# A change to a kernel

A Trainium2 kernel in Tile. Each change is traced through the code before it is run; then its result is given, and at the end why.

## The inputs

From the reference program:

~~~python
D_MODEL = 2048
BATCH = 1
SEQ = 512
DEPTH = 2
HEAD_DIM = 128
N_HEADS_NA = 6
N_HEADS_DIL = 6
N_HEADS_MEM = 4
W_NA = N_HEADS_NA * HEAD_DIM
W_DIL = N_HEADS_DIL * HEAD_DIM
W_MEM = N_HEADS_MEM * HEAD_DIM
MIX_WIDTH = W_NA + W_DIL + W_MEM
IN_SPLITS = (W_NA,) * 4 + (W_DIL,) * 4 + (W_MEM,) * 2
IN_COLS = sum(IN_SPLITS)
N_MEM = 256
GRID_W = 64
NA_WIN_ROWS = 8
NA_WIN_COLS = 16
NA_QCOL_BLOCK = 16
NA_KCOL_BLOCK = 32
DIL_CONFIGS = ((128, 1), (512, 4), (2048, 16))
ROPE_THETA = 10000.0
EPS = 1e-6
NEG = -1e30
SCALE = HEAD_DIM ** -0.5
kernel_name = "hybrid_natten_dilated_memory_encoder"
_drawn_inputs = setup_inputs
def setup_inputs(seed: int = 0) -> dict:
    key = jax.random.key(seed)
    ks = jax.random.split(key, 10)
    f32 = jnp.float32
    x = jax.random.normal(ks[0], (BATCH, SEQ, D_MODEL), f32)
    mem = jax.random.normal(ks[1], (BATCH, N_MEM, D_MODEL), f32)
    norm_g = 1.0 + 0.02 * jax.random.normal(ks[2], (DEPTH, D_MODEL), f32)
    w_in = jax.random.normal(ks[3], (DEPTH, D_MODEL, IN_COLS), f32) * D_MODEL ** -0.5
    na_rpb = 0.02 * jax.random.normal(ks[4], (DEPTH, N_HEADS_NA, 2 * NA_WIN_ROWS - 1, 2 * NA_WIN_COLS - 1), f32)
    mem_norm_g = 1.0 + 0.02 * jax.random.normal(ks[5], (D_MODEL,), f32)
    w_mem_kv = jax.random.normal(ks[6], (DEPTH, D_MODEL, 2 * W_MEM), f32) * D_MODEL ** -0.5
    w_out = jax.random.normal(ks[7], (DEPTH, MIX_WIDTH, D_MODEL), f32) * MIX_WIDTH ** -0.5
    final_g = 1.0 + 0.02 * jax.random.normal(ks[8], (D_MODEL,), f32)
    return {"x": x, "mem": mem, "norm_g": norm_g, "w_in": w_in, "na_rpb": na_rpb,
            "mem_norm_g": mem_norm_g, "w_mem_kv": w_mem_kv, "w_out": w_out, "final_g": final_g}
def setup_inputs(seed=0):
    import zlib
    import numpy as np
    out = dict(_drawn_inputs(seed))
    spreads = {}
    factors = {'norm_g': 8.0, 'na_rpb': 8.0, 'mem_norm_g': 8.0, 'final_g': 2.864}
    for name, (base, spread) in spreads.items():
        noise = np.random.default_rng([zlib.crc32(name.encode()), seed]).standard_normal(out[name].shape)
        drawn = base * np.exp(spread * noise) if base else spread * noise
        out[name] = __import__('jax').numpy.asarray(drawn.astype(out[name].dtype))
    for name, factor in factors.items():
        out[name] = (out[name] * factor).astype(out[name].dtype)
    return out
~~~

## The kernel

This version passes the check below.

~~~python
import math
from contextlib import ExitStack
import concourse.bass as bass
import concourse.tile as tile
from concourse import mybir
from concourse.masks import make_identity
from concourse._compat import with_exitstack
F32 = mybir.dt.float32
F32R = mybir.dt.float32r
I32 = mybir.dt.int32
BF16 = mybir.dt.bfloat16
AF = mybir.ActivationFunctionType
ALU = mybir.AluOpType
AX = mybir.AxisListType
PSUM = bass.MemoryType.PSUM
DRAM = bass.MemoryType.DRAM
P = 128
T = 512
D = 2048
KO = D // P
NL = 2
H_NA, H_DL, H_M = 6, 6, 4
NMEM = 256
SCALE = P ** -0.5
EPS = 1e-6
NEG = -1e30
W_HALF = 1024
AHEAD = 3
W_BUFS = 4
U_BUFS = 62
LAST = 2
NA_TIMES = (5.0, 1.3, 2.5)
DIL_TIMES = (7.0, 1.3, 3.0)
MEM_TIMES = (4.0, 0.7, 3.0)
FIRST_LOADS = (1, 3, 2, 2, 2, 2, 2, 2)
SEQ = (
    [("v", 0)]
    + [(s, h) for h in range(2) for s in ("naq", "nak")]
    + [("mk", h) for h in range(H_M)]
    + [("mv", 0)]
    + [("mq", h) for h in range(H_M)]
    + [(s, h) for h in range(2, 4) for s in ("naq", "nak")]
    + [("v", 1)]
    + [(s, h) for h in range(4, 6) for s in ("naq", "nak")]
    + [(s, h) for h in range(2) for s in ("dlq", "dlk")]
    + [("v", 2)]
    + [(s, h) for h in range(2, 6) for s in ("dlq", "dlk")]
    + [("g", j) for j in range(16)]
    + [("o", j) for j in range(16)]
)
MIX = [("m", h) for h in range(H_M)] + [("na", h) for h in range(H_NA)] + [("dl", h) for h in range(H_DL)]
NA_KB = [(0, 2), (0, 3), (1, 4), (2, 4)]
NA_OFF = [384, 0, 0, 640]
@with_exitstack
def hybrid_kernel(ctx: ExitStack, tc: tile.TileContext, xT, memT, gains, rpbw, wts, cs_tab, dil_tab, na_tab, outT):
    nc = tc.nc
    cpool = ctx.enter_context(tc.tile_pool(name="cpool", bufs=1))
    sb = ctx.enter_context(tc.tile_pool(name="sb", bufs=2))
    ps = ctx.enter_context(tc.tile_pool(name="ps", bufs=1, space=PSUM))
    dpool = ctx.enter_context(tc.tile_pool(name="dpool", bufs=1, space=DRAM))
    uid = [0]
    def nm(s):
        uid[0] += 1
        return f"{s}_{uid[0]}"
    def f32t(tag, bufs, n=T):
        return sb.tile([P, n], F32, tag=tag, bufs=bufs, name=nm(tag))
    def f32rt(tag, bufs, n=T):
        return sb.tile([P, n], F32R, tag=tag, bufs=bufs, name=nm(tag))
    def u32():
        return f32t("u", U_BUFS)
    def u32r():
        return f32rt("u", U_BUFS)
    def tmp(n=T):
        return sb.tile([P, T], F32, tag="tmp", bufs=4, name=nm("tmp"))[:, :n]
    def acc_bank():
        return ps.tile([P, T], F32, tag="acc", bufs=4, name=nm("acc"))
    def sc_bank():
        return ps.tile([P, T], F32, tag="sc", bufs=3, name=nm("sc"))
    def stat():
        return sb.tile([P, 1], F32, tag="stat", bufs=24, name=nm("stat"))
    ident = cpool.tile([P, P], F32, tag="ident", name="ident")
    make_identity(nc, ident)
    ones = cpool.tile([P, P], F32, tag="ones", name="ones")
    nc.gpsimd.memset(ones, 1.0)
    g_sb = cpool.tile([P, 4 * KO], F32, tag="g_sb", name="g_sb")
    nc.sync.dma_start(out=g_sb, in_=gains)
    dil_sb = cpool.tile([P, 7 * P], F32, tag="dil_sb", name="dil_sb")
    namask = cpool.tile([P, 7 * P], F32, tag="namask", name="namask")
    rope_c = cpool.tile([P, T], F32, tag="rope_c", name="rope_c")
    rope_s = cpool.tile([P, T], F32, tag="rope_s", name="rope_s")
    rstd = cpool.tile([P, T], F32, tag="rstd", name="rstd")
    rstd_tok = cpool.tile([P, 4], F32, tag="rstd_tok", name="rstd_tok")
    rstd_m = cpool.tile([P, NMEM], F32, tag="rstd_m", name="rstd_m")
    rstd_mtok = cpool.tile([P, 2], F32, tag="rstd_mtok", name="rstd_mtok")
    ssq = cpool.tile([P, T], F32, tag="ssq", name="ssq")
    xs = dpool.tile([KO, P, T], F32, tag="xs", name="xs")
    stream = []
    for layer in range(NL):
        at = 0
        for key in SEQ:
            tiles = 4 if key[0] in ("v", "mv") else 1
            if layer + 1 < NL or key not in [("o", j) for j in range(KO - LAST, KO)]:
                stream += [(layer, key, at + i // 2, i % 2) for i in range(2 * tiles)]
            at += tiles
    ready = []
    used = [0]
    first_loads = []
    def load_half(layer, at, half, pieces=1):
        raw, hi, lo = f32t("wr", W_BUFS, W_HALF), f32rt("wh", W_BUFS, W_HALF), f32rt("wl", W_BUFS, W_HALF)
        n = W_HALF // pieces
        for c in range(0, W_HALF, n):
            nc.sync.dma_start(out=raw[:, c:c + n], in_=wts[layer, at, :, half * W_HALF + c:half * W_HALF + c + n])
            split(raw[:, c:c + n], hi[:, c:c + n], lo[:, c:c + n])
        return hi, lo
    def next_half(layer, key):
        n = used[0]
        assert stream[n][:2] == (layer, key)
        while len(ready) < min(n + 1 + AHEAD, len(stream)):
            m = len(ready)
            if m < len(FIRST_LOADS):
                for _ in range(FIRST_LOADS[m]):
                    first_loads.pop(0)()
            ready.append(load_half(stream[m][0], stream[m][2], stream[m][3], 2 if m == 0 else 1))
        used[0] += 1
        w, ready[n] = ready[n], None
        return w
    def split(x, hi, lo):
        nc.scalar.copy(hi, x)
        nc.vector.tensor_tensor(lo, x, hi.bitcast(F32), ALU.subtract)
        return hi, lo
    def split_scaled(x, g, hi, lo):
        nc.scalar.activation(hi, x, AF.Copy, scale=g)
        nc.vector.scalar_tensor_tensor(lo, x, g, hi.bitcast(F32), ALU.mult, ALU.subtract)
        return hi, lo
    clock = [0.0]
    steps = []
    def pump():
        while steps and steps[0][0] <= clock[0]:
            steps.pop(0)[1]()
    def flush():
        while steps:
            steps.pop(0)[1]()
    def mm3(out, a, b, start, stop):
        nc.tensor.matmul(out, lhsT=a[0], rhs=b[0], start=start, stop=False)
        nc.tensor.matmul(out, lhsT=a[0], rhs=b[1], start=False, stop=False)
        nc.tensor.matmul(out, lhsT=a[1], rhs=b[0], start=False, stop=stop)
        clock[0] += 3 * out.shape[-1] / 2400.0
    def gemm_t(l, key, act, n=T):
        acc = acc_bank()
        for half in range(2):
            hi, lo = next_half(l, key)
            for k8 in range(8):
                ko = half * 8 + k8
                sl = slice(k8 * P, (k8 + 1) * P)
                mm3(acc[:, :n], (hi[:, sl], lo[:, sl]), act[ko], ko == 0, ko == KO - 1)
                pump()
        return acc
    def gemm_v(l, key, act, ntok, hook=None):
        accs = [acc_bank() for _ in range(ntok)]
        for q in range(8):
            hi, lo = next_half(l, key)
            if hook is not None:
                hook(q)
            for t in range(ntok):
                ts = slice(t * P, (t + 1) * P)
                for kk in range(2):
                    ko = 2 * q + kk
                    sl = slice(kk * 512, (kk + 1) * 512)
                    mm3(accs[t], (act[ko][0][:, ts], act[ko][1][:, ts]), (hi[:, sl], lo[:, sl]),
                        ko == 0, ko == KO - 1)
                    pump()
        return accs
    def add_square(src, first, n=T, acc=None):
        acc = ssq if acc is None else acc
        if first:
            nc.scalar.activation(acc[:, :n], src, AF.Square)
        else:
            sq = tmp(n)
            nc.scalar.activation(sq, src, AF.Square)
            nc.vector.tensor_tensor(acc[:, :n], acc[:, :n], sq, ALU.add)
    def rsqrt(out, src_ps, n):
        a = sb.tile([P, 4], F32, tag="rs", bufs=4, name=nm("rs"))[:, :n]
        nc.vector.tensor_scalar(a, src_ps, 1.0 / D, EPS, ALU.mult, ALU.add)
        u = sb.tile([P, 4], F32, tag="rs", bufs=4, name=nm("rs"))[:, :n]
        nc.vector.tensor_single_scalar(u.bitcast(I32), a.bitcast(I32), 1, op=ALU.logical_shift_right)
        nc.vector.tensor_scalar(out.bitcast(I32), u.bitcast(I32), -1.0, 1597463007.0, ALU.mult, ALU.add)
        for _ in range(3):
            nc.vector.tensor_tensor(u, out, out, ALU.mult)
            nc.vector.scalar_tensor_tensor(u, u, -0.5, a, ALU.mult, ALU.mult)
            nc.vector.scalar_tensor_tensor(out, u, 1.5, out, ALU.add, ALU.mult)
    def rms_scales(bc, tok, n, *accs):
        nt = n // P
        pt = sc_bank()
        for t in range(nt):
            for i, acc in enumerate(accs):
                nc.tensor.matmul(pt[:, t:t + 1], lhsT=acc[:, t * P:(t + 1) * P], rhs=ones[:, 0:1],
                                 start=i == 0, stop=i == len(accs) - 1)
        rsqrt(tok, pt[:, :nt], nt)
        pb = sc_bank()
        for t in range(nt):
            dg = sb.tile([P, P], F32, tag="dg", bufs=2, name=nm("dg"))
            nc.vector.tensor_scalar(dg, ident, tok[:, t:t + 1], None, ALU.mult)
            nc.tensor.matmul(pb[:, t * P:(t + 1) * P], lhsT=ones, rhs=dg, start=True, stop=True)
        if bc is not None:
            nc.scalar.copy(bc, pb[:, :n])
        return pb
    def attend(q, score, v, order, first, gap, wait):
        out = u32()
        probs, pts, bank = {}, {}, []
        def scores(qt):
            probs[qt] = score(qt)
        def transposes(n):
            tr = sc_bank()
            qs = order[n][1]
            w = len(qs) * P
            for i, (qt, col) in enumerate(qs):
                nc.tensor.transpose(tr[:, i * P:(i + 1) * P], probs[qt][:, col:col + P], ident)
            clock[0] += len(qs) * 0.107
            pts[n] = split(tr[:, :w], f32rt("pth", 2)[:, :w], f32rt("ptl", 2)[:, :w])
        def values(n):
            kt, qs = order[n]
            if n == 0:
                bank.append(ps.tile([P, T], F32, tag="pv", bufs=1, name=nm("pv")))
            c0 = qs[0][0] * P
            mm3(bank[0][:, c0:c0 + len(qs) * P], v[kt], pts.pop(n), n == 0, n == len(order) - 1)
            if n == len(order) - 1:
                nc.scalar.copy(out, bank[0])
        at = clock[0] + first
        for qt in range(4):
            steps.append((at, lambda qt=qt: scores(qt)))
            at += gap
        at += wait
        for n in range(len(order) + 1):
            if n < len(order):
                steps.append((at, lambda n=n: transposes(n)))
            if n > 0:
                steps.append((at, lambda n=n - 1: values(n)))
            at += 2 * gap
        steps.sort(key=lambda s: s[0])
        return out
    def softmax(s, w, neg_max, scale, src):
        l = stat()
        nc.scalar.activation(s[:, :w], src, AF.Exp, bias=neg_max, scale=scale, accum_out=l)
        r = stat()
        nc.vector.reciprocal(r, l)
        nc.vector.tensor_scalar(s[:, :w], s[:, :w], r, None, ALU.mult)
        return s
    def biased_scores(q, k, qt, k0, k1, bias):
        w = k1 - k0
        sc = sc_bank()
        qs = slice(qt * P, (qt + 1) * P)
        mm3(sc[:, :w], (q[0][:, qs], q[1][:, qs]), (k[0][:, k0:k1], k[1][:, k0:k1]), True, True)
        s = f32t("p", 4)
        neg_max = stat()
        nc.vector.tensor_tensor_reduce(out=s[:, :w], in0=sc[:, :w], in1=bias, scale=-1.0, scalar=3e38,
                                       op0=ALU.add, op1=ALU.min, accum_out=neg_max)
        return softmax(s, w, neg_max, -1.0, s[:, :w])
    def na_head(l, h, q, k, v):
        e = sb.tile([P, 384], F32, tag="e", bufs=2, name=nm("e"))
        nc.sync.dma_start(out=e, in_=rpbw[l, h])
        nab = sb.tile([P, 7 * P], F32, tag="nab", bufs=1, name=nm("nab"))
        ev = e.rearrange("p (r u c) -> p u r c", r=8, u=3)
        def score(cb):
            if cb == 0:
                for off, b0, nb in ((0, 0, 3), (384, 1, 2), (640, 0, 2)):
                    o = nab[:, off:off + nb * P].rearrange("p (u r c) -> p u r c", u=nb, r=8)
                    m = namask[:, off:off + nb * P].rearrange("p (u r c) -> p u r c", u=nb, r=8)
                    nc.gpsimd.tensor_tensor(o, ev[:, b0:b0 + nb], m, ALU.add)
            k0, k1 = NA_KB[cb]
            w = (k1 - k0) * P
            return biased_scores(q, k, cb, k0 * P, k1 * P, nab[:, NA_OFF[cb]:NA_OFF[cb] + w])
        order = []
        for kt in (0, 3, 1, 2):
            order.append((kt, [(cb, (kt - NA_KB[cb][0]) * P) for cb in range(4) if NA_KB[cb][0] <= kt < NA_KB[cb][1]]))
        return attend(q, score, v, order, *NA_TIMES)
    def dil_head(q, k, v):
        def score(qt):
            return biased_scores(q, k, qt, 0, T, dil_sb[:, (3 - qt) * P:(7 - qt) * P])
        return attend(q, score, v, [(kt, [(qt, kt * P) for qt in range(4)]) for kt in range(4)], *DIL_TIMES)
    def mem_head(q, mk, v):
        def score(qt):
            sc = sc_bank()
            qs = slice(qt * P, (qt + 1) * P)
            mm3(sc[:, :NMEM], (q[0][:, qs], q[1][:, qs]), mk, True, True)
            neg_max = stat()
            nc.vector.tensor_reduce(neg_max, sc[:, :NMEM], AX.X, ALU.max, negate=True)
            return softmax(f32t("p", 4), NMEM, neg_max, 1.0, sc[:, :NMEM])
        return attend(q, score, v, [(kt, [(qt, kt * P) for qt in range(4)]) for kt in range(2)], *MEM_TIMES)
    def act_tile(l, ko, x):
        return split_scaled(x, g_sb[:, l * KO + ko:l * KO + ko + 1], u32r(), u32r())
    xraw = []
    def load_x():
        x = f32t("p", 4)
        nc.sync.dma_start(out=x, in_=xT[len(xraw)])
        xraw.append(x)
    first_loads += [load_x] * KO
    act = []
    for l in range(NL):
        mem = []
        macc = sb.tile([P, NMEM], F32, tag="e", bufs=2, name=nm("macc")) if l == 0 else None
        def memory_tile():
            raw = u32()
            k2 = len(mem) // 2
            nc.sync.dma_start(out=raw.rearrange("p (k n) -> p k n", k=2),
                              in_=memT[2 * k2:2 * k2 + 2].rearrange("k p n -> p k n"))
            hi, lo = u32r(), u32r()
            for i in range(2):
                ko, c = 2 * k2 + i, slice(i * NMEM, (i + 1) * NMEM)
                mem.append(split_scaled(raw[:, c], g_sb[:, 2 * KO + ko:2 * KO + ko + 1], hi[:, c], lo[:, c]))
                if l == 0:
                    add_square(raw[:, c], ko == 0, NMEM, macc)
        def beside_first(q):
            if l == 0:
                for ko in range(len(act), min(2 * q + 4, KO)):
                    x = xraw[ko]
                    act.append(act_tile(0, ko, x))
                    add_square(x, ko == 0)
            if q == (6 if l == 0 else 1):
                rms_scales(rstd, rstd_tok, T, ssq)
        def qk_tile(key, scale):
            acc = gemm_t(l, key, act)
            t = u32()
            nc.vector.scalar_tensor_tensor(t, acc, scale, rstd, ALU.mult, ALU.mult)
            return split(t, u32r(), u32r())
        def rope_tile(key, scale):
            acc = gemm_t(l, key, act)
            t, u = u32(), tmp()
            nc.vector.scalar_tensor_tensor(t, acc, scale, rope_c, ALU.mult, ALU.mult)
            nc.vector.scalar_tensor_tensor(u[64:], acc[:64], scale, rope_s[:64], ALU.mult, ALU.mult)
            nc.vector.scalar_tensor_tensor(u[:64], acc[64:], scale, rope_s[64:], ALU.mult, ALU.mult)
            nc.vector.tensor_tensor(t, t, u, ALU.add)
            return split(t, u32r(), u32r())
        def v_split(accs, scales):
            out = []
            for t, acc in enumerate(accs):
                out.append(split_scaled(acc, scales[:, t:t + 1], u32r(), u32r()))
            return out
        def head_v(v, i):
            return [(hi[:, i * P:(i + 1) * P], lo[:, i * P:(i + 1) * P]) for hi, lo in v]
        def memory_heads():
            if l == 0:
                rms_scales(rstd_m, rstd_mtok, NMEM, macc)
            mk = []
            for h in range(H_M):
                if h % 2 == 0:
                    hi, lo = u32r(), u32r()
                t = tmp(NMEM)
                c = slice((h % 2) * NMEM, (h % 2 + 1) * NMEM)
                acc = gemm_t(l, ("mk", h), mem, NMEM)
                nc.vector.tensor_tensor(t, acc[:, :NMEM], rstd_m, ALU.mult)
                mk.append(split(t, hi[:, c], lo[:, c]))
            mv = v_split(gemm_v(l, ("mv", 0), mem, 2), rstd_mtok)
            for h in range(H_M):
                o["m", h] = mem_head(qk_tile(("mq", h), SCALE), mk[h], head_v(mv, h))
        o = {}
        for n in range(H_NA + H_DL):
            if n % 4 == 0:
                v = v_split(gemm_v(l, ("v", n // 4), act, 4, beside_first if n == 0 else None), rstd_tok)
                if n == 0:
                    if l == 0:
                        nc.sync.dma_start(out=namask, in_=na_tab)
                        nc.sync.dma_start(out=dil_sb, in_=dil_tab)
                    nc.sync.dma_start(out=rope_c, in_=cs_tab[0])
                    nc.sync.dma_start(out=rope_s, in_=cs_tab[1])
                    nc.gpsimd.tensor_tensor(rope_c, rope_c, rstd, ALU.mult)
                    nc.gpsimd.tensor_tensor(rope_s, rope_s, rstd, ALU.mult)
            if n == 2:
                memory_heads()
            if n < H_NA:
                q = qk_tile(("naq", n), SCALE)
                k = qk_tile(("nak", n), 1.0)
                for _ in range(4 if n < 2 else 0):
                    memory_tile()
                o["na", n] = na_head(l, n, q, k, head_v(v, n % 4))
            else:
                q = rope_tile(("dlq", n - H_NA), SCALE)
                k = rope_tile(("dlk", n - H_NA), 1.0)
                o["dl", n - H_NA] = dil_head(q, k, head_v(v, n % 4))
        mix = []
        for j, head in enumerate(MIX):
            acc = gemm_t(l, ("g", j), act)
            z, e = tmp(), tmp()
            nc.vector.tensor_tensor(z, acc, rstd, ALU.mult)
            nc.scalar.activation(e, z, AF.Exp, scale=-1.0)
            nc.vector.tensor_scalar(e, e, 1.0, None, ALU.add)
            nc.vector.reciprocal(e, e)
            y = o[head]
            nc.vector.tensor_tensor(y, y, z, ALU.mult)
            nc.vector.tensor_tensor(y, y, e, ALU.mult)
            mix.append(split(y, u32r(), u32r()))
        assert not steps
        act = []
        out = []
        for j in range(KO if l + 1 < NL else KO - LAST):
            old = f32t("p", 4)
            nc.sync.dma_start(out=old, in_=xT[j] if l == 0 else xs[j])
            acc = gemm_t(l, ("o", j), mix)
            x = u32()
            nc.vector.tensor_tensor(x, acc, old, ALU.add)
            add_square(x, j == 0)
            if l + 1 < NL:
                nc.sync.dma_start(out=xs[j], in_=x)
                act.append(act_tile(l + 1, j, x))
            else:
                nc.scalar.activation(x, x, AF.Copy, scale=g_sb[:, 3 * KO + j:3 * KO + j + 1])
                out.append(x)
    cols = range(KO - LAST, KO)
    olds, ws = [], []
    for j in cols:
        old = f32t("p", 4)
        nc.sync.dma_start(out=old, in_=xs[j])
        olds.append(old)
        ws.append([])
        for c in range(4):
            raw = u32()
            nc.sync.dma_start(out=raw, in_=wts[NL - 1, 80 - KO + j, :, c * T:(c + 1) * T])
            ws[-1].append(split(raw, u32r(), u32r()))
        out.append(u32())
    n = T // 2
    spans = [slice(0, n), slice(n, T)]
    squares = [[ssq[:, ts]] for ts in spans]
    def project(half, i):
        ts, j = spans[half], cols[i]
        acc = acc_bank()
        for ko in range(KO):
            w, sl = ws[i][ko // 4], slice(ko % 4 * P, (ko % 4 + 1) * P)
            mm3(acc[:, :n], (w[0][:, sl], w[1][:, sl]), (mix[ko][0][:, ts], mix[ko][1][:, ts]), ko == 0, ko == KO - 1)
        x = out[j][:, ts]
        nc.vector.tensor_tensor(x, acc[:, :n], olds[i][:, ts], ALU.add)
        sq = tmp(n)
        nc.scalar.activation(sq, x, AF.Square)
        squares[half].append(sq)
        nc.scalar.activation(x, x, AF.Copy, scale=g_sb[:, 3 * KO + j:3 * KO + j + 1])
    def scales(half):
        return rms_scales(None, rstd_tok[:, 2 * half:2 * half + 2], n, *squares[half])
    def finish(half, bc):
        ts = spans[half]
        for j, x in enumerate(out):
            nc.vector.tensor_tensor(x[:, ts], x[:, ts], bc[:, :n], ALU.mult)
            queue = nc.sync if j % 2 == 0 else nc.scalar
            queue.dma_start(out=outT[j][:, ts], in_=x[:, ts])
    project(0, 0)
    project(0, 1)
    project(1, 0)
    bc = scales(0)
    project(1, 1)
    finish(0, bc)
    finish(1, scales(1))
ROWS, GRID_W, CB = 8, 64, 16
def _tables(np):
    tok = np.arange(T).reshape(ROWS, 4, CB).transpose(1, 0, 2).reshape(T)
    half = P // 2
    inv = np.power(np.float32(10000.0), -np.arange(half, dtype=np.float32) / np.float32(half)).astype(np.float32)
    ang = tok.astype(np.float32)[None, :] * inv[:, None]
    cos, sin = np.cos(ang).astype(np.float32), np.sin(ang).astype(np.float32)
    cs = np.stack([np.concatenate([cos, cos]), np.concatenate([sin, -sin])])
    r, c = np.divmod(np.arange(P), CB)
    dlt = ((r[None, None] - r[:, None, None]) * GRID_W + (np.arange(7)[None, :, None] - 3) * CB
           + c[None, None] - c[:, None, None])
    n = (np.abs(dlt) <= 64).astype(int) + ((dlt % 4 == 0) & (np.abs(dlt) <= 256)) + (dlt % 16 == 0)
    dil = np.array([NEG, 0.0, math.log(2.0), math.log(3.0)], np.float32)[n].reshape(P, 7 * P)
    na = []
    for cb, blocks in ((1, (0, 1, 2)), (0, (0, 1)), (3, (2, 3))):
        col = cb * CB + c
        start = np.clip(col - CB // 2, 0, GRID_W - CB)
        for kb in blocks:
            kc = kb * CB + c
            ok = (kc[None] >= start[:, None]) & (kc[None] < start[:, None] + CB)
            na.append(np.where(ok, 0.0, NEG).astype(np.float32))
    return tok, cs, dil, np.concatenate(na, axis=1)
def _layout(np, i):
    tok, cs, dil, na = _tables(np)
    w_in, w_kv, w_out = (np.asarray(i[k], np.float32) for k in ("w_in", "w_mem_kv", "w_out"))
    start = {}
    at = 0
    for name, width in zip(("naq", "nak", "nav", "nag", "dlq", "dlk", "dlv", "dlg", "mq", "mg"),
                           (768,) * 8 + (512,) * 2):
        start[name] = at
        at += width
    wts = np.empty((NL, 80, P, D), np.float32)
    for l in range(NL):
        at = 0
        vcols = np.concatenate([w_in[l][:, start["nav"]:start["nav"] + 768],
                                w_in[l][:, start["dlv"]:start["dlv"] + 768]], axis=1)
        rows = np.concatenate([np.arange(P) + {"m": 12, "na": 0, "dl": 6}[s] * P + h * P for s, h in MIX])
        for s, j in SEQ:
            if s in ("v", "mv"):
                a = w_kv[l][:, 512:] if s == "mv" else vcols[:, j * 512:(j + 1) * 512]
                wts[l, at:at + 4] = a.reshape(4, 4, P, 512).transpose(0, 2, 1, 3).reshape(4, P, D)
                at += 4
                continue
            if s == "mk":
                a = w_kv[l][:, j * P:(j + 1) * P]
            elif s == "o":
                a = w_out[l][rows, j * P:(j + 1) * P]
            elif s == "g":
                head, h = MIX[j]
                c0 = start[head + "g"] + h * P if head != "m" else start["mg"] + h * P
                a = w_in[l][:, c0:c0 + P]
            else:
                a = w_in[l][:, start[s] + j * P:start[s] + (j + 1) * P]
            wts[l, at] = a.reshape(KO, P, P).transpose(1, 0, 2).reshape(P, D)
            at += 1
    gains = np.concatenate([np.asarray(g, np.float32).reshape(KO, P).T for g in
                            (i["norm_g"][0], i["norm_g"][1], i["mem_norm_g"], i["final_g"])], axis=1)
    pad = np.pad(np.asarray(i["na_rpb"], np.float32), ((0, 0), (0, 0), (0, 0), (16, 16)))
    rpbw = np.stack([pad[:, :, 7 - r:15 - r, 15 - c:63 - c] for r in range(ROWS) for c in range(CB)],
                    axis=2).reshape(NL, H_NA, P, ROWS * 48)
    return {
        "xT": np.ascontiguousarray(np.asarray(i["x"], np.float32)[0][tok].T).reshape(KO, P, T),
        "memT": np.ascontiguousarray(np.asarray(i["mem"], np.float32)[0].T).reshape(KO, P, NMEM),
        "gains": np.ascontiguousarray(gains),
        "rpbw": np.ascontiguousarray(rpbw),
        "wts": wts,
        "cs": np.ascontiguousarray(cs),
        "dil": np.ascontiguousarray(dil),
        "na": np.ascontiguousarray(na),
    }, tok
def kernel(**inputs):
    import numpy as np
    import concourse.bacc as bacc
    from concourse.bass_utils import run_bass_kernel_spmd
    arrays, tok = _layout(np, inputs)
    nc = bacc.Bacc("TRN2", target_bir_lowering=False, num_devices=1, dynamic_dma_scratch_size=1024)
    feeds, args = {}, []
    for name, a in arrays.items():
        feeds[f"in_{name}"] = a
        args.append(nc.dram_tensor(f"in_{name}", a.shape, F32, kind="ExternalInput").ap())
    args.append(nc.dram_tensor("outT", (KO, P, T), F32, kind="ExternalOutput").ap())
    with tile.TileContext(nc) as tc:
        hybrid_kernel(tc, *args)
    r = run_bass_kernel_spmd(nc, [feeds], core_ids=[0])
    got = np.asarray(r.results[0]["outT"]).reshape(D, T)
    out = np.empty((1, T, D), np.float32)
    out[0, tok] = got.T
    return out
~~~

## The check

Each version is built for the chip and then run in the instruction-level simulator with its race detector on. The run must end, and the outputs must be finite and agree with the reference within bounds. A version can fail by a data race, a semaphore race, a deadlock, NaN or inf, wrong values, a read of memory that it has not written, or a refusal by the build. The simulator fills memory that was never written with NaN and refuses most reads of bytes that still belong to an earlier tile. Tile gives a tile its slot at its first write; tiles of one tag take their slots in the order in which the code first writes them, while other ready work may be reordered; a deadlock over slots is found when the kernel is built. The race detector takes semaphore waits and drains, with what follows from them, as order. Queue order serves between TensorE's matmuls and transposes, except in the row-tile case below; on another engine it does not order a compute instruction's write after an earlier compute instruction's read, whatever the distance. It also counts as data races, when nothing orders them, two engines on one PSUM bank and 32-partition quadrant, reads included; two matmuls from different row tiles of one tiling mode into one bank and quadrant; and two Pool instructions in which different Q7 cores both read or both write the same 16 partitions, the cores being counted from each operand's start partition. A wait on an engine's compute instruction covers its earlier compute instructions. Most reads of SBUF or PSUM bytes last written under another tensor's name are refused, padding included.

## Change 1, to the kernel above

~~~diff
--- before.py
+++ after.py
@@ -48,6 +48,9 @@
     + [("g", j) for j in range(16)]
     + [("o", j) for j in range(16)]
 )
+WPOS = {}
+for _key in SEQ:
+    WPOS[_key] = sum(4 if s in ("v", "mv") else 1 for s, _ in SEQ[:len(WPOS)])
 MIX = [("m", h) for h in range(H_M)] + [("na", h) for h in range(H_NA)] + [("dl", h) for h in range(H_DL)]
 NA_KB = [(0, 2), (0, 3), (1, 4), (2, 4)]
 NA_OFF = [384, 0, 0, 640]
@@ -182,8 +185,7 @@
         a = sb.tile([P, 4], F32, tag="rs", bufs=4, name=nm("rs"))[:, :n]
         nc.vector.tensor_scalar(a, src_ps, 1.0 / D, EPS, ALU.mult, ALU.add)
         u = sb.tile([P, 4], F32, tag="rs", bufs=4, name=nm("rs"))[:, :n]
-        nc.vector.tensor_single_scalar(u.bitcast(I32), a.bitcast(I32), 1, op=ALU.logical_shift_right)
-        nc.vector.tensor_scalar(out.bitcast(I32), u.bitcast(I32), -1.0, 1597463007.0, ALU.mult, ALU.add)
+        nc.vector.tensor_scalar(out.bitcast(I32), a.bitcast(I32), -0.5, 1597463007.0, ALU.mult, ALU.add)
         for _ in range(3):
             nc.vector.tensor_tensor(u, out, out, ALU.mult)
             nc.vector.scalar_tensor_tensor(u, u, -0.5, a, ALU.mult, ALU.mult)
@@ -294,6 +296,7 @@
         nc.sync.dma_start(out=x, in_=xT[len(xraw)])
         xraw.append(x)
     first_loads += [load_x] * KO
+    cols_at = {KO - LAST - 5: KO - LAST, KO - LAST - 3: KO - LAST + 1}
     act = []
     for l in range(NL):
         mem = []
@@ -338,8 +341,6 @@
         def head_v(v, i):
             return [(hi[:, i * P:(i + 1) * P], lo[:, i * P:(i + 1) * P]) for hi, lo in v]
         def memory_heads():
-            if l == 0:
-                rms_scales(rstd_m, rstd_mtok, NMEM, macc)
             mk = []
             for h in range(H_M):
                 if h % 2 == 0:
@@ -347,6 +348,8 @@
                 t = tmp(NMEM)
                 c = slice((h % 2) * NMEM, (h % 2 + 1) * NMEM)
                 acc = gemm_t(l, ("mk", h), mem, NMEM)
+                if l == 0 and h == 0:
+                    rms_scales(rstd_m, rstd_mtok, NMEM, macc)
                 nc.vector.tensor_tensor(t, acc[:, :NMEM], rstd_m, ALU.mult)
                 mk.append(split(t, hi[:, c], lo[:, c]))
             mv = v_split(gemm_v(l, ("mv", 0), mem, 2), rstd_mtok)
@@ -366,11 +369,11 @@
                     nc.gpsimd.tensor_tensor(rope_s, rope_s, rstd, ALU.mult)
             if n == 2:
                 memory_heads()
+            for _ in range(4 if n < 2 else 0):
+                memory_tile()
             if n < H_NA:
                 q = qk_tile(("naq", n), SCALE)
                 k = qk_tile(("nak", n), 1.0)
-                for _ in range(4 if n < 2 else 0):
-                    memory_tile()
                 o["na", n] = na_head(l, n, q, k, head_v(v, n % 4))
             else:
                 q = rope_tile(("dlq", n - H_NA), SCALE)
@@ -391,7 +394,17 @@
         assert not steps
         act = []
         out = []
+        olds, ws = {}, {}
         for j in range(KO if l + 1 < NL else KO - LAST):
+            if l + 1 == NL and j in cols_at:
+                i = cols_at[j]
+                olds[i] = u32()
+                nc.sync.dma_start(out=olds[i], in_=xs[i])
+                ws[i] = []
+                for c in range(4):
+                    raw = u32()
+                    nc.sync.dma_start(out=raw, in_=wts[l, WPOS["o", i], :, c * T:(c + 1) * T])
+                    ws[i].append(split(raw, u32r(), u32r()))
             old = f32t("p", 4)
             nc.sync.dma_start(out=old, in_=xT[j] if l == 0 else xs[j])
             acc = gemm_t(l, ("o", j), mix)
@@ -405,28 +418,18 @@
                 nc.scalar.activation(x, x, AF.Copy, scale=g_sb[:, 3 * KO + j:3 * KO + j + 1])
                 out.append(x)
     cols = range(KO - LAST, KO)
-    olds, ws = [], []
-    for j in cols:
-        old = f32t("p", 4)
-        nc.sync.dma_start(out=old, in_=xs[j])
-        olds.append(old)
-        ws.append([])
-        for c in range(4):
-            raw = u32()
-            nc.sync.dma_start(out=raw, in_=wts[NL - 1, 80 - KO + j, :, c * T:(c + 1) * T])
-            ws[-1].append(split(raw, u32r(), u32r()))
-        out.append(u32())
+    out += [u32() for _ in cols]
     n = T // 2
     spans = [slice(0, n), slice(n, T)]
     squares = [[ssq[:, ts]] for ts in spans]
-    def project(half, i):
-        ts, j = spans[half], cols[i]
+    def project(half, j):
+        ts = spans[half]
         acc = acc_bank()
         for ko in range(KO):
-            w, sl = ws[i][ko // 4], slice(ko % 4 * P, (ko % 4 + 1) * P)
+            w, sl = ws[j][ko // 4], slice(ko % 4 * P, (ko % 4 + 1) * P)
             mm3(acc[:, :n], (w[0][:, sl], w[1][:, sl]), (mix[ko][0][:, ts], mix[ko][1][:, ts]), ko == 0, ko == KO - 1)
         x = out[j][:, ts]
-        nc.vector.tensor_tensor(x, acc[:, :n], olds[i][:, ts], ALU.add)
+        nc.vector.tensor_tensor(x, acc[:, :n], olds[j][:, ts], ALU.add)
         sq = tmp(n)
         nc.scalar.activation(sq, x, AF.Square)
         squares[half].append(sq)
@@ -435,15 +438,16 @@
         return rms_scales(None, rstd_tok[:, 2 * half:2 * half + 2], n, *squares[half])
     def finish(half, bc):
         ts = spans[half]
-        for j, x in enumerate(out):
-            nc.vector.tensor_tensor(x[:, ts], x[:, ts], bc[:, :n], ALU.mult)
-            queue = nc.sync if j % 2 == 0 else nc.scalar
-            queue.dma_start(out=outT[j][:, ts], in_=x[:, ts])
-    project(0, 0)
-    project(0, 1)
-    project(1, 0)
+        for j0 in range(0, KO, 4):
+            y = f32t("wr", W_BUFS, W_HALF).rearrange("p (j n) -> p j n", j=4)
+            for j in range(4):
+                nc.vector.tensor_tensor(y[:, j], out[j0 + j][:, ts], bc[:, :n], ALU.mult)
+            nc.sync.dma_start(out=outT[j0:j0 + 4, :, ts].rearrange("j p n -> p j n"), in_=y)
+    project(0, cols[0])
+    project(0, cols[1])
+    project(1, cols[0])
     bc = scales(0)
-    project(1, 1)
+    project(1, cols[1])
     finish(0, bc)
     finish(1, scales(1))
 ROWS, GRID_W, CB = 8, 64, 16
~~~

### Trace

1. The diff in order.
 - `WPOS`: host table, key to weight-tile index.
 - `rsqrt`: drops the shift and seeds `out` straight from `a`; tag `rs`.
 - `cols_at = {9: 14, 11: 15}`.
 - `rms_scales(rstd_m, ...)` moves behind the `mk` 0 GEMM; tags `sc`, `rs`, `dg`.
 - `memory_tile()` calls move ahead of `qk_tile`; tags `u`, `e`, `tmp`.
 - Layer 1's `o` loop now loads `olds` and `ws` at `j` = 9 and 11; `olds` moves from tag `p` to tag `u`.
 - `project` is indexed by column number.
 - `finish` writes into four-column `wr` tiles and stores four columns per DMA.

2. `WPOS`: the right side is evaluated before the key is stored, so `len(WPOS)` is the key's position. `v` gives 3 × 4 and `mv` gives 4. The single keys are 12 `naq`/`nak`, 4 `mk`, 4 `mq`, 12 `dlq`/`dlk`, 16 `g` and 16 `o`. The total is 16 + 64 = 80, so `("o", 14)` is 78, equal to the old `80 - KO + j`. Closed.

3. `rsqrt`: does anything read `u` unwritten? The first use is now `nc.vector.tensor_tensor(u, out, out, ALU.mult)`, a write. The seed is −0.5 times the bits plus the magic number. The Trainium skill says VectorE computes in fp32, exact only below 2^24, so the old form was also rounded at its second operation. The difference is a seed rounding, which three Newton steps absorb. Closed.

4. `rms_scales` for memory: `macc` is complete after the eighth `memory_tile` at `n` = 1. `rstd_m` is written by `nc.scalar.copy(bc, ...)` before `nc.vector.tensor_tensor(t, acc[:, :NMEM], rstd_m, ...)`, and `rstd_mtok` before `v_split`. One `acc` bank is held meanwhile, and the `sc` banks free through `tensor_tensor_reduce`, `split` and the reads in `rms_scales`. Closed.

5. Moved `memory_tile`: do `u` slots run out at `n` = 1? Live are `act` 32, `v` 8, first memory tiles 8, and `q0`,`k0` 4, which is 52. Four more tiles bring 8, reaching 60; the last one peaks at 52 + 6 + raw + hi + lo = 61. Head 0's scores are stepped at 5.0, 6.3, 7.6 and 8.9, inside `q1`'s GEMM of 16·3·512/2400 = 10.24, so `q0`,`k0` free without a further `u` slot. Then 56 + `q1` 2 + head 0's output 1 + `k1`'s t, hi, lo 3 = 62. It fits. On tag `e`, `macc` is still first written before head 0's `e`. Closed.

6. Early loads: who writes the bytes? `xs[14]` and `xs[15]` were stored in layer 0, and Tile orders that DRAM read after the store. `stream` skips `("o", 14)` and `("o", 15)` in the last layer, so `next_half`'s assertion holds. Data order closes.

7. Slots of tag `u` in layer 1's `o` loop, with `U_BUFS = 62`. By then `act` and the heads' `y` have had their last reads. `mix` holds 16 × (hi, lo) = 32 and is read by every `o` GEMM and every `project`.
 - `j` = 0..8: `x` takes 9, giving 41.
 - `j` = 9: `olds[14]` 1 and `ws[14]` 8 give 50 once raws free; `x9` 51.
 - `j` = 10: `x10` 52.
 - `j` = 11: `olds[15]` 53; before the last chunk 59, then raw 60, hi 61, lo 62. It fits, and raw leaves 61. `x11` makes 62.
 - `j` = 12: `x12` is the 63rd.
 `x0`..`x11` are read by `finish`, at the very end.

8. How did the passing code live with 32 + 14 + 16 + 2 = 64? There `x0`..`x13` came first (46). The second column's last lo would be the 63rd: 46 + 8 + 6 + raw + hi + lo. It could wait, because `ws[0]` was already written. The matmuls of `project(0, 0)` and `project(1, 0)` need only `ws[0]`, `mix` and `acc` banks, not `out`. The banks go to (0,0), then (0,1), whose first matmul has its weights, then (1,0). All are within four banks, so `ws[0]`'s 8 slots could free while (0,1) waited. The constant is consistent with ready work being reordered.

9. Can the same escape serve `x12` now? `nc.vector.tensor_tensor(x, acc, old, ALU.add)` is `x12`'s first write, and it is also what frees `o` 12's `acc` bank. Tag `acc` has `bufs=4`, first written in code order:
 - bank 1: `o` 12, held until `x12` is written;
 - bank 2: `o` 13, held until `x13` is written;
 - bank 3: `project(0, 14)`, held until `out[14]` is written;
 - bank 4: `project(0, 15)`, held until `out[15]` is written;
 - `project(1, 14)` needs a fifth.
 `x13`, `out[14]` and `out[15]` stand behind `x12` in the `u` order, so none of these banks frees.

10. What could give back a `u` slot at that point? `ws[14]` needs the matmuls of `project(1, 14)`, which lack a bank. `ws[15]` needs `project(1, 15)`, behind it. `olds[14]` and `olds[15]` are last read in those same second-half projects. `mix` needs both second halves. `x0`..`x11` need `finish(0, bc)` and `finish(1, ...)`, which follow all projects. The raw chunks are already counted as gone. Every holder of the 62 slots waits for a bank, and every bank waits for a `u` slot: a closed cycle, independent of timing.

11. Could weights or `old` tiles break the cycle? `old` for 12 and 13 sits in tag `p`, unrelated to `u`; the `wr`/`wh`/`wl` halves for `o` 12 and 13 only let those GEMMs run. Neither releases a `u` tile. The cycle stands.

12. `finish`: `y` is [128, 4, 256], 1024 elements, matching `W_HALF`. Each `y[:, j]` is written by VectorE before the DMA, and `outT[j0:j0 + 4, :, ts]` rearranged to `p j n` has the same shape. The PSUM operand is the single `bc`. `wr` has been released by the stream. Nothing wrong here.

13. Forecast: data, indices and operands hold, but the early `ws` and the move of `olds` into tag `u` put 18 long-lived tiles ahead of `x12`. The 63rd tile then waits on slots that only work behind it frees, with all four `acc` banks tied up. This is met when the slots are assigned at build, on every schedule: a deadlock.

Verdict before the run: it deadlocks (chance of passing: 5 in 100).

### Result

The version deadlocked.

~~~text
DeadlockException: Deadlock detected!
Tile u_2848_14178 (needed by I-14179, InstTensorTensor from kernel.py::412) is waiting for a slot of tag 'u' of pool 'sb' (bufs=62); all of that tag's slots are held by u_2518_12094, u_2519_12095, u_2542_12217, u_2543_12218, u_2553_12290, u_2554_12291, u_2564_12363, u_2565_12364, u_2575_12436, u_2576_12437, u_2586_12509, u_2587_12510, u_2597_12582, u_2598_12583, u_2608_12655, u_2609_12656, u_2619_12728, u_2620_12729, u_2630_12801, u_2631_12802, u_2641_12874, u_2642_12875, u_2652_12947, u_2653_12948, u_2663_13020, u_2664_13021, u_2674_13093, u_2675_13094, u_2685_13166, u_2686_13167, u_2696_1323 [cut]
Tile acc_2860_14349 (needed by I-14350, InstMatmult from kernel.py::147) is waiting for a slot of tag 'acc' of pool 'ps' (bufs=4); all of that tag's slots are held by acc_2844_14123, acc_2851_14186, acc_2856_14243, acc_2858_14296.
If the tiles on a line above must be live at the same time, raise bufs= for their tag or give some of them another tag.
  line 534, in kernel: with tile.TileContext(nc) as tc:
~~~

## Trying a fix

Steps 7, 9 and 10 found it: `u_2848_14178` is `x12`, the 63rd tile of tag `u` (bufs=62). `acc_2860_14349` is `project(1, 14)`, wanting a fifth bank. A repair must let `x12` and `x13` be written; moving `olds` back to tag `p` frees two slots.

~~~diff
--- before.py
+++ after.py
@@ -399,5 +399,5 @@
             if l + 1 == NL and j in cols_at:
                 i = cols_at[j]
-                olds[i] = u32()
+                olds[i] = f32t("p", 4)
                 nc.sync.dma_start(out=olds[i], in_=xs[i])
                 ws[i] = []
~~~

With `olds` in `p`, `mix` 32, `ws` 16 and `x0`..`x13` 14 make exactly 62. `out[14]` still waits, but the banks of `o` 12 and 13 are free, so `project(1, 14)` can run and release the 8 tiles of `ws[14]`. Tag `p` keeps two of four slots for `old`. The remaining risk is the full `u` tag, which relies on the same reordering as the passing kernel, and a later fault in the new `finish` that the deadlock hid. Chance of passing: 88 in 100.

The patched version passed the check.

The run confirms that moving `olds` alone ends the deadlock; the patched version passed, but was not run on a chip. The patch cures the fault and keeps both early loads; it leaves `old` two slots of `p`. "relies on the same reordering as the passing kernel" is false: there `project(1, 0)` had to overtake `project(0, 1)`, here no TensorE overtaking is needed.

## Why change 1 failed

The rule that decides is the settled one of the check: tiles of one tag are first written in code order, and a deadlock over slots is found at build. Before the change, `x0` to `x13` were written ahead of any `ws`, with `olds` in tag `p`. The banks of the loop's last columns were therefore free, and `project(1, 0)` could run and release its weights.

On a chip. The build stops while the instructions are being ordered, so no program exists and nothing reaches a chip.

The trace in hindsight. The trace's forecast was right, by the real cause. Steps 7, 9 and 10 decided it and hold: the slot count, the banks held and the closed cycle.

Step 8's account of the old order was not observed in a printed schedule, but the slot count leaves the passing kernel no other way.

The failing version stopped at the build, so it tested none of the values. The patched version keeps the `rsqrt` seed, `WPOS` and the grouped stores of `finish`, and it passed. That agrees with steps 2, 3 and 12, though no run tested those hunks one by one.

To carry over. When a change prefetches tiles into a shared tag or moves long-lived tiles into it, count the slots at each later first write in code order. Then ask whether the work that would free a slot needs a bank, or a slot of any tag, that is given back only after the waiting tile is written.
